# A change to a kernel

A Trainium2 kernel in raw Bass. Each change is traced through the code before it is run; then its result is given, and at the end why.

## The inputs

From the reference program:

~~~python
D_MODEL = 1024
BATCH = 1
SEQ = 128
DEPTH = 1
DEC_BATCH = 1
DEC_SEQ = 512
PAST_LEN = 128
GRID_W = 64
GLA_HEADS = 4
GLA_DK = D_MODEL // 16
GLA_DV = D_MODEL // 8
GLA_WIDTH = GLA_HEADS * GLA_DV
GATE_RANK = 16
GATE_NORM = 16.0
CHUNK = 64
POOL_WINDOWS = (2, 4, 8, 16)
POOL_GROUPS = 4
POOL_WIDTH = D_MODEL // 2
POOL_GC = POOL_WIDTH // POOL_GROUPS
MIX_WIDTH = GLA_WIDTH + POOL_WIDTH
N_EXPERTS = 16
CAPACITY_FACTOR = 2
D_FF_EXPERT = ((8 * D_MODEL // 3 + 127) // 128) * 128
SPLITS = (GLA_HEADS * GLA_DK, GLA_HEADS * GLA_DK, GLA_WIDTH, GLA_WIDTH, GATE_RANK, GATE_RANK, POOL_WIDTH)
IN_COLS = sum(SPLITS)
EPS = 1e-6
kernel_name = "hybrid_gla_pool_ecmoe_diffusion_step"
_drawn_inputs = setup_inputs
def setup_inputs(seed: int = 0) -> dict:
    key = jax.random.key(seed)
    ks = jax.random.split(key, 24)
    f32 = jnp.float32
    D = D_MODEL
    nrm = lambda k, shape, s: jax.random.normal(k, shape, f32) * s
    st_shape = (DEC_BATCH, DEPTH, GLA_HEADS, GLA_DK, GLA_DV)
    return {
        "x_prompt": nrm(ks[0], (BATCH, SEQ, D), 1.0),
        "x_sample": nrm(ks[1], (DEC_BATCH, DEC_SEQ, D), 1.0),
        "state_gla_fwd": nrm(ks[2], st_shape, 1.0),
        "state_gla_bwd": nrm(ks[3], st_shape, 1.0),
        "c": nrm(ks[4], (DEC_BATCH, D), 1.0),
        "c_ctx": nrm(ks[5], (D,), 1.0),
        "norm_mix_g": 1.0 + nrm(ks[6], (DEPTH, D), 0.02),
        "w_ada": nrm(ks[7], (DEPTH, D, 6 * D), 0.5 * D ** -0.5),
        "b_ada": nrm(ks[8], (DEPTH, 6 * D), 0.02),
        "w_in": nrm(ks[9], (DEPTH, D, IN_COLS), D ** -0.5),
        "w_a_up_f": nrm(ks[10], (DEPTH, GATE_RANK, GLA_HEADS * GLA_DK), GATE_RANK ** -0.5),
        "b_a_f": nrm(ks[11], (DEPTH, GLA_HEADS * GLA_DK), 0.1),
        "w_a_up_b": nrm(ks[12], (DEPTH, GATE_RANK, GLA_HEADS * GLA_DK), GATE_RANK ** -0.5),
        "b_a_b": nrm(ks[13], (DEPTH, GLA_HEADS * GLA_DK), 0.1),
        "gla_norm_g": 1.0 + nrm(ks[14], (DEPTH, GLA_DV), 0.02),
        "w_pool": nrm(ks[15], (DEPTH, POOL_GROUPS, POOL_GC, POOL_GC), POOL_GC ** -0.5),
        "pool_scale": 1.0 + nrm(ks[16], (DEPTH, POOL_WIDTH), 0.1),
        "w_out": nrm(ks[17], (DEPTH, MIX_WIDTH, D), MIX_WIDTH ** -0.5),
        "norm_ffn_g": 1.0 + nrm(ks[18], (DEPTH, D), 0.02),
        "w_router": nrm(ks[19], (DEPTH, D, N_EXPERTS), D ** -0.5),
        "w_e_gate": nrm(ks[20], (DEPTH, N_EXPERTS, D, D_FF_EXPERT), D ** -0.5),
        "w_e_up": nrm(ks[21], (DEPTH, N_EXPERTS, D, D_FF_EXPERT), D ** -0.5),
        "w_e_down": nrm(ks[22], (DEPTH, N_EXPERTS, D_FF_EXPERT, D), D_FF_EXPERT ** -0.5),
        "final_norm_g": 1.0 + nrm(ks[23], (D,), 0.02),
    }
def setup_inputs(seed=0):
    import zlib
    import numpy as np
    out = dict(_drawn_inputs(seed))
    spreads = {}
    factors = {'state_gla_fwd': 8.0,
     'state_gla_bwd': 8.0,
     'gla_norm_g': 8.0,
     'norm_ffn_g': 8.0,
     'final_norm_g': 2.905}
    for name, (base, spread) in spreads.items():
        noise = np.random.default_rng([zlib.crc32(name.encode()), seed]).standard_normal(out[name].shape)
        drawn = base * np.exp(spread * noise) if base else spread * noise
        out[name] = __import__('jax').numpy.asarray(drawn.astype(out[name].dtype))
    for name, factor in factors.items():
        out[name] = (out[name] * factor).astype(out[name].dtype)
    return out
~~~

## The kernel

This version passes the check below. Parts that the changes do not touch are left out, as marked.

~~~python
from contextlib import ExitStack
import concourse.bass as bass
from concourse import mybir
F32 = mybir.dt.float32
F32R = mybir.dt.float32r
U32 = mybir.dt.uint32
ALU = mybir.AluOpType
ACT = mybir.ActivationFunctionType
AX_X = mybir.AxisListType.X
P = 128
D = 1024
KD = D // P
L_LAT, L_CTX = 512, 128
T_LAT = L_LAT // P
TILES = T_LAT + 1
NTOK = L_LAT + L_CTX
LAT, CTX = 0, 1
# ... lines 18 to 27 left out
UNIT = 2048
RAW_SLOTS = 11
PRE_RING = 3
SPLIT = 3
# ... lines 32 to 36 left out
RING, EXP_UNIT = 12, 3 * D
EXP_UNITS = 24
ADA_FIRST = 4
ADA_BLOCKS = 6 * D // 512
ADA_ORDER = (0, 2, 1, 3)
PRE = [("ada", b, kh) for b in ADA_ORDER[2:] for kh in range(2)]
WIN_BLOCKS = (0, 512, 1568, 1024)
WIN0 = len(PRE) - 1
# ... lines 45 to 56 stand in the diff
NSPLIT = WIN_UNITS + 4
# ... lines 58 to 66 stand in the diff
    return n - WIN0 if n < ADA0 else WIN_UNITS + n - WOUT0 + 1
def pre_split(n):
    if n < ADA0:
        return (split_count(n) - 1) % SPLIT
    return n - WOUT0
# ... lines 72 to 78 stand in the diff
    order = []
    for ph in range(PHASES):
        order += [(kind, ph, q) for kind in ("gate", "up") for q in range(4)]
    return order + [("down", ph, q) for ph in range(PHASES) for q in range(4)]
BODY = expert_units()
assert len(BODY) == EXP_UNITS and EXP_UNITS % RING == 0
# ... lines 85 to 90 left out
def build(nc, x_prompt, x_sample, state_fwd, state_bwd, c, c_ctx, norm_mix_g, w_ada, b_ada, w_in,
# ... lines 92 to 95 left out
    with ctx:
        base = (nc.sbuf_base + 63) // 64 * 64
        KB = 1024
        RAW = base
        HT = RAW + PRE_RING * UNIT * 4
        ST = HT + 40 * KB
        SPL = RAW + RAW_SLOTS * UNIT * 4
        DR = SPL + 2 * SPLIT * UNIT * 4
        EX = DR + 40 * KB
        L0 = RAW + RING * EXP_UNIT * 4
        assert L0 == DR + 8 * KB
        def at(name, shape, dt, offset):
            return nc.alloc_sbuf_tensor_at(name, shape, dt, offset=offset)
        raw = at("raw", [P, RAW_SLOTS, UNIT], F32, RAW)
        ring = at("ring", [P, RING, EXP_UNIT], F32, RAW)
        w_hi = at("w_hi", [P, SPLIT, UNIT], F32R, SPL)
        w_lo = at("w_lo", [P, SPLIT, UNIT], F32R, SPL + SPLIT * UNIT * 4)
# ... lines 113 to 126 left out
        parts_of = keep("parts_of", [P, 2])
# ... lines 128 to 136 left out
        modrow_at = here[0]
        modrow = keep("modrow", [P, 2, 512])
# ... lines 139 to 148 left out
        gfc = at("gfc", [P, 256], F32, late + 10 * KB)
        x_all = at("x_all", [P, TILES, D], F32, ST)
        zaT = at("zaT", [4 * RANK + 1, NTOK], F32, ST + 20 * KB)
        vecs = at("vecs", [V_ROWS, P], F32, ST + 23 * KB)
        lt = at("lt", [P, TILES, 512], F32, ST)
        S = at("S", [P, 24, HP, DV], F32, ST)
# ... lines 155 to 160 stand in the diff
        w0_hi = at("w0_hi", [P, UNIT], F32R, DR)
        w0_lo = at("w0_lo", [P, UNIT], F32R, DR + 8 * KB)
        junk = at("junk", [P, D], F32, late + 8 * KB)
        hT = at("hT", [P, KD, NTOK], F32, DR + 20 * KB)
        proj = at("proj", [P, TILES, 4, 512], F32, DR)
        mix = at("mix", [P, TILES, 2, KD, P], F32R, DR)
# ... lines 167 to 175 left out
        pT = at("pT", [P, 4, NTOK], F32, HT + 30 * KB)
        ojunk = at("ojunk", [P, P], F32, EX + K_POOL * 4 + 2 * KB)
        mrows = at("mrows", [48, P], F32, EX + K_POOL * 4 + 2560)
        wtmp = at("wtmp", [P, 512], F32, EX + K_POOL * 4)
        xn2 = at("xn2", [P, TILES, D], F32, HT)
        xT = at("xT", [P, KD, P], F32, HT + 20 * KB)
# ... lines 182 to 188 stand in the diff
        sg = at("sg", [P, ROW_TILES, GCOLS], F32, L0 + 6144)
        hid = at("hid", [P, ROW_TILES, GCOLS], F32, L0 + 10368)
        hidT = at("hidT", [P, PHASES, ROW_TILES, DC, TOK], F32, L0 + 14592)
        yab = at("yab", [P, 512], F32, L0 + 23040)
        yc = at("yc", [P, 256], F32, L0 + 25088)
        ycw = at("ycw", [P, D], F32, L0 + 26 * KB)
# ... lines 195 to 226 left out
        psum = ctx.enter_context(nc.psum_tensor("bank", [P, 8, 512], F32))
        bank = [psum[:, n, :] for n in range(8)]
        def last_bank(t):
            b = (0, 2, 4, 6, 0)[t]
            return psum[:, b:b + 2, :].rearrange("p b n -> p (b n)")
        def hT_part(lo, k):
# ... lines 233 to 243 stand in the diff
        def mix_at(m):
            return (m + HEADS) % KD
        def o_bank(t, par):
            b = bank[(0, 1, 2)[t // 2] if par == 0 else (3, 4, 7)[t // 2]]
            return b[:, t % 2 * 256:t % 2 * 256 + 256].rearrange("p (h v) -> p h v", h=HP)
        xs_dram = nc.dram_tensor("xs_dram", (NTOK, D), F32).ap()
        xn2_dram = nc.dram_tensor("xn2_dram", (NTOK, D), F32).ap()
        acc_dram = nc.dram_tensor("acc_dram", (NTOK + TOK - CAP_CTX, D), F32).ap()
        rows_dram = nc.dram_tensor("rows_dram", (3, 2, D), F32).ap()
        def sem(name):
            return ctx.enter_context(nc.semaphore(name))
        vec_in, id_in, const_in, pos_in, w0_in = map(sem, ("vec_in", "id_in", "const_in", "pos_in", "w0_in"))
# ... lines 256 to 263 stand in the diff
        hi_done, lo_done, unit_used = map(sem, ("hi_done", "lo_done", "unit_used"))
        act_step, dve_step, pool_step = map(sem, ("act_step", "dve_step", "pool_step"))
        cleared, pool_turn = sem("cleared"), sem("pool_turn")
        padded = sem("padded")
        vecT_ps, vecT_sb, cond_set, parts_set = map(sem, ("vecT_ps", "vecT_sb", "cond_set", "parts_set"))
        x_pos, x_sq, x_rt, x_norm = map(sem, ("x_pos", "x_sq", "x_rt", "x_norm"))
        xT_act, xT_dve = map(sem, ("xT_act", "xT_dve"))
        mod_row, mod_ps, mod_done, gate_ps, gate_out, gate_in, gatef_sb = map(sem, ("mod_row", "mod_ps", "mod_done", "gate_ps", "gate_out", "gate_in", "gatef_sb"))
        xT_ps, hl_done, hc_done, h_hi, h_lo = map(sem, ("xT_ps", "hl_done", "hc_done", "h_hi", "h_lo"))
        wza_h, wza_l, za_ps, za_sb = map(sem, ("wza_h", "wza_l", "za_ps", "za_sb"))
        la_ps, la_abs, la_exp, la_min, la_ln, la_done = map(sem, ("la_ps", "la_abs", "la_exp", "la_min", "la_ln", "la_done"))
        win_ps, evac_act, evac_dve = map(sem, ("win_ps", "evac_act", "evac_dve"))
        g_s1, g_exp, g_kst, g_attn, g_kstT, g_mask, g_kcopy, g_kv, g_kvs = map(sem, (
            "g_s1", "g_exp", "g_kst", "g_attn", "g_kstT", "g_mask", "g_kcopy", "g_kv", "g_kvs"))
        scan_done, o_ps, o_sq, o_rt, o_n = map(sem, ("scan_done", "o_ps", "o_sq", "o_rt", "o_n"))
        p_ps, p_sb, m_ps, m_hi, m_lo = map(sem, ("p_ps", "p_sb", "m_ps", "m_hi", "m_lo"))
        wo_ps, wo_ev, x2_sq, x2_rt, x2_n = map(sem, ("wo_ps", "wo_ev", "x2_sq", "x2_rt", "x2_n"))
        xt_ps, xt_act, xt_dve, lg_ps, wrt_set, brow_ps, brow_set = map(sem, (
# ... lines 282 to 288 stand in the diff
        silu_done, hid_done, hT_done, y_done, gate_set = map(sem, ("silu_done", "hid_done", "hT_done", "y_done", "gate_set"))
        y_free = sem("y_free")
        f_sq, f_rt, f_done, f_add, own_ps, own_set = map(sem, ("f_sq", "f_rt", "f_done", "f_add", "own_ps", "own_set"))
        def rows(ap):
            return ap.rearrange("(k p) n -> p k n", p=P)
        def pre_source(n):
            kind, b, kh = PRE[n]
            if kind == "ada":
                w, c0 = w_ada[0], b * 512
            elif kind == "win":
                w, c0 = w_in[0], WIN_BLOCKS[b]
            else:
                w, c0 = w_out[0], b * 512
            return rows(w[kh * 512:(kh + 1) * 512, c0:c0 + 512])
# ... lines 303 to 306 left out
                return w_e_down[0, first:EXPERTS][e, cols, :].rearrange("(p c) n -> p c n", c=DC)[:, rows_, :]
            w = (w_e_up if kind == "up" else w_e_gate)[0, first:EXPERTS]
            return w[e, :, cols].rearrange("(p c) n -> p c n", c=CH)[:, rows_, :]
        def ring_unit(j):
            kind, _, q = BODY[j]
# ... lines 312 to 318 stand in the diff
            lo, hi = (0, L_LAT) if s == LAT else (L_LAT, NTOK)
            return dram[lo:hi, :].rearrange("(t p) d -> p t d", p=P)
        def mix_scale(m):
            return vecT[:, V_GGLA:V_GGLA + 1] if m < HEADS else vecT[:, V_PSC + m - HEADS:V_PSC + m - HEADS + 1]
        POOL_MIX, POOL_CTX = ((4, 5), (6, 2), (7, 7), (5, 1)), 4
# ... lines 324 to 326 left out
        def _(sp):
            def load(dst, src, done):
                sp.dma_start(dst, src).then_inc(done, 16)
            for row, v, n in ((V_C, c[0], KD), (V_CCTX, c_ctx, KD), (V_BADA, b_ada[0], 48), (V_GMIX, norm_mix_g[0], KD)):
                load(vecs[row:row + n, :], v.rearrange("(k p) -> k p", p=P), vec_in)
            for q in range(4):
                b, kh = ADA_ORDER[q // 2], q % 2
                load(ada_f[q].rearrange("p (k n) -> p k n", k=4), rows(w_ada[0, kh * 512:(kh + 1) * 512, b * 512:(b + 1) * 512]), ada_in[q])
            load(raw[:, W0_SLOT, :].rearrange("p (k n) -> p k n", k=4), rows(w_in[0, 0:512, WIN_BLOCKS[0]:WIN_BLOCKS[0] + 512]), w0_in)
            for n in range(NPRE):
                if n >= FRONT:
                    last = [q for q in range(n) if pre_slot(q) == pre_slot(n)]
                    if last and PRE[last[-1]][0] == "ada":
                        _, b, kh = PRE[last[-1]]
# ... lines 341 to 349 stand in the diff
                    for h in range(2):
                        sp.dma_start(gfab[64 * h:64 * h + 64, :], b_ada[0:1, 5 * D + 512 * h:5 * D + 512 * h + 512].broadcast_to([64, 512])).then_inc(gate_bias, 16)
                    for q in range(4):
                        sp.dma_start(gfc[32 * q:32 * q + 32, :], b_ada[0:1, 5 * D + 256 * q:5 * D + 256 * q + 256].broadcast_to([32, 256])).then_inc(gate_bias, 16)
                if n == FRONT - 1:
                    load(wza[:, :, :], rows(w_in[0, :, 1536:1568]), small_in)
                    load(wpool[:, :, :], w_pool[0].rearrange("g c d -> c g d"), small_in)
                    load(wrt[:, :, :], rows(w_router[0]), small_in)
                    load(const[:, P:K_COLS], consts[:, P:K_COLS], const_in)
            def expert_load(j, e, first):
                load(ring_unit(j), expert_source(e, first, *BODY[j]), ring_full[EXP_SLOTS[j % RING]])
            def fill(n):
# ... lines 362 to 382 stand in the diff
                else:
                    sp.wait_ge(unit_used, unit(j - RING, 0) + 1)
                expert_load(j, 0, 0)
            with sp.Fori(0, EXPERTS - 1) as i:
                for j in range(EXP_UNITS):
                    sp.wait_ge(unit_used, unit(j - RING + EXP_UNITS, i) + 1)
                    expert_load(j, i, 1)
            sp.wait_ge(unit_used, unit(RING + 1, EXPERTS - 1) + 1)
            sp.wait_ge(scattered, 32 * (EXPERTS - 1))
            for t in range(TILES):
                load(acc_sb[:, t, :], acc_dram[t * P:(t + 1) * P, :], tile_in[t])
            sp.dma_start(fin_g[:, :], final_norm_g.unsqueeze(0).broadcast_to([P, D])).then_inc(fin_in, 16)
            for t in range(TILES):
                sp.wait_ge(f_done, t + 1)
                dst = y_sample[0, t * P:(t + 1) * P, :] if t < T_LAT else y_prompt[0]
                load(dst, acc_sb[:, t, :], out_done)
            sp.wait_ge(out_done, 16 * TILES)
        @block.gpsimd
        def _(pool):
# ... lines 402 to 421 left out
            pool.wait_ge(mod_done, ADA_FIRST + 1)
            pool.dma_start(tile_rows(xs_dram, LAT), x_all[:, 0:T_LAT, :]).then_inc(xs_out, 16)
            pool.wait_ge(xs_out, 16)
            pool.wait_ge(la_done, TILES)
            for direction, st in ((0, state_fwd), (1, state_bwd)):
                t, ch = (0, 0) if direction == 0 else (T_LAT - 1, 1)
                slot = state_slot(t, ch, direction, True)
                for hp in range(HP):
                    pool.dma_start(S[:, slot, hp, :], st[0, 0, 2 * hp:2 * hp + 2].rearrange("a d v -> (a d) v")).then_inc(state_in, 16)
                slot = state_slot(T_LAT, 0 if direction == 0 else 1, direction, True)
                nc.gpsimd.memset(S[:, slot, :, :], 0.0).then_inc(cleared, 1)
            pool.wait_ge(scan_done, HP)
            for direction, out in ((0, out_fwd), (1, out_bwd)):
                slot = state_slot(T_LAT, 1 if direction == 0 else 0, direction, False)
                for hp in range(HP):
                    pool.dma_start(out[0, 0, 2 * hp:2 * hp + 2].rearrange("a d v -> (a d) v"), S[:, slot, hp, :]).then_inc(state_in, 16)
            pool.wait_ge(mod_row, ADA_BLOCKS - 1)
# ... lines 439 to 442 left out
            for st in range(2):
                pool.dma_start(gate_a[:, st, :], rows_dram[0, st:st + 1, :].broadcast_to([P, D])).then_inc(gate_in, 16)
            pool.wait_ge(o_ps, TILES)
            pool.wait_ge(state_in, 16 * 8)
            pool.dma_start(x2[:, 0:T_LAT, :], tile_rows(xs_dram, LAT)).then_inc(x_back, 16)
# ... lines 448 to 454 left out
            for t in range(TILES):
                tok = slice(t * P, (t + 1) * P)
                pool.wait_ge(wo_ev, 2 * t + 2)
                pool.dma_start(acc_dram[tok, :], x2[:, t, :]).then_inc(acc_out, 16)
                if t == 0:
                    pool.dma_start(acc_dram[NTOK:, :], x2[0:TOK - CAP_CTX, t, :]).then_inc(acc_out, 16)
                pool.wait_ge(x2_n, t + 1)
                pool.dma_start(xn2_dram[tok, :], xn2[:, t, :]).then_inc(xn2_out, 16)
            pool.wait_ge(xn2_out, 16 * TILES)
            def gather(t, idx):
# ... lines 465 to 471 stand in the diff
            pool.wait_ge(idx_sb, 2)
            gather(2, idxG[:, 2:3])
            pool.wait_ge(idx_sb, 4)
            nc.gpsimd.memset(ycw[:, :], 0.0).then_inc(padded, 1)
            step(nc.gpsimd.tensor_copy(idx_f[:, :], idxS[:, 2 * EXPERTS - 2:2 * EXPERTS]))
# ... lines 477 to 515 left out
        def _(act):
# ... lines 517 to 524 left out
            def high(u):
                act.wait_ge(raw_full[pre_slot(u)], 16 * (pre_loads(pre_slot(u), u) + 1))
                if pre_split(u) < SPLIT:
                    if slot_user(u) is not None:
                        act.wait_ge(unit_used, split_count(slot_user(u)))
# ... lines 530 to 532 left out
                hi = w_hi[:, pre_split(u), :] if pre_split(u) < SPLIT else w_hix[:, :]
                nc.scalar.copy(hi, raw[:, pre_slot(u), :]).then_inc(hi_done, 1)
# ... lines 535 to 543 left out
            nc.scalar.copy(vecT[:, :], bank[7][:, 0:V_ROWS]).then_inc(vecT_sb, 1)
# ... lines 545 to 553 left out
            def turned(t):
                act.wait_ge(xT_ps, 2 * t + 1)
                nc.scalar.copy(hT[:, 0:4, t * P:(t + 1) * P], bank[2 * (t % 2)][:, :].rearrange("p (k n) -> p k n", k=4)).then_inc(xT_act, 1)
            def mod_rows(b):
                q = place_of(b)
                act.wait_ge(ada_used, ada_count(b, 1))
                if q >= 2:
                    act.wait_ge(mod_ps, q - 1)
                nc.scalar.copy(modrow[:, q % 2, :], ada_bank(b)[:, :]).then_inc(mod_row, 1)
            def high_row(k):
                act.wait_ge(hl_done, k + 1)
                act.wait_ge(hc_done, k + 1)
                nc.scalar.copy(hT_part(0, k), hT[:, k, :]).then_inc(h_hi, 1)
# ... lines 567 to 572 left out
            mod_rows(0)
# ... lines 574 to 576 left out
            nc.scalar.copy(w0_hi[:, :], raw[:, W0_SLOT, :]).then_inc(w0_h, 1)
            mod_rows(2)
# ... lines 579 to 583 left out
            nc.scalar.copy(wza_hi[:, :, 0:2 * RANK], wza[:, :, :]).then_inc(wza_h, 1)
            nc.scalar.copy(wza_both[:, :, 0:2 * RANK], wza[:, :, :]).then_inc(wza_h, 1)
            mod_rows(1)
            high(WIN0 + 1)
            mod_rows(3)
# ... lines 589 to 592 left out
            for b in range(4):
# ... lines 594 to 606 left out
                for t in range(TILES) if b == 3 else range(0, TILES, 2):
                    if t < TILES - 1:
                        act.wait_ge(win_ps, (TILES - 1) * b + t + 1)
                    else:
                        act.wait_ge(unit_used, split_count(WIN0 + 2 * b + 1))
# ... lines 612 to 622 left out
            for t in range(TILES):
# ... lines 624 to 628 left out
                nc.scalar.copy(kst[:, t % 2], bank[6][:, :].rearrange("p (c t) -> p c t", c=4)).then_inc(g_kcopy, 1)
                mod_rows(ADA_FIRST + t)
# ... lines 631 to 633 left out
                for ch in range(2):
                    act.wait_ge(g_kv, 2 * t + ch + 1)
                    kv = bank[7 - ch][:, :].rearrange("p (a h v) -> p a h v", a=2, h=HP)
                    for direction in range(2):
                        slot = state_slot(t, ch, direction, False)
                        nc.scalar.copy(S[:, slot], kv[:, direction]).then_inc(g_kvs, 1)
                if t == TILES - 1:
                    mod_rows(9)
                    high(WOUT0)
            for t in range(TILES):
                act.wait_ge(p_ps, t + 1)
                nc.scalar.copy(pT[:, :, t * P:(t + 1) * P], bank[5 + t % 2][:, :].rearrange("p (g t) -> p g t", g=4)).then_inc(p_sb, 1)
# ... lines 646 to 657 left out
                    for h in range(HEADS):
                        nc.scalar.activation(ojunk[:, :], o_bank(t, h % 2)[:, h // 2, :], ACT.Square,
                                             accum_out=ss[:, t * HEADS + h:t * HEADS + h + 1]).then_inc(o_sq, 1)
                        act.wait_ge(o_sq, t * HEADS + h + 1)
                cols = slice(tiles[0] * HEADS, tiles[-1] * HEADS + HEADS)
                nc.scalar.activation(rstd[:, cols], ss[:, cols], ACT.Sqrt, bias=eps[:, :], scale=1.0 / DV).then_inc(o_rt, 1)
# ... lines 664 to 669 stand in the diff
            o_squares((2, 3))
            o_squares((4,))
            mix_high(HEAD_MIX, HEAD_CTX, HEADS + 1)
            high(WOUT0 + 3)
            def square_row(t):
                act.wait_ge(wo_ev, 2 * t + 2)
# ... lines 676 to 678 left out
            def turned_row(t, q):
# ... lines 680 to 682 left out
                nc.scalar.copy(xT[:, 4 * q:4 * q + 4, :], bank[4 + q][:, :].rearrange("p (k n) -> p k n", k=4)).then_inc(xt_act, 1)
# ... lines 684 to 692 left out
            turned_row(T_LAT - 1, 0)
            exps(T_LAT - 1)
            nc.scalar.activation(rstd[:, TILES:TILES + 1], eps[:, :], ACT.Sqrt).then_inc(primed, 1)
            square_row(T_LAT)
            act.wait_ge(x2_rc, 1)
            nc.scalar.activation(xn2[:, T_LAT, :], x2[:, T_LAT, :], ACT.Copy, scale=rstd[:, T_LAT:TILES]).then_inc(x2_n, 1)
# ... lines 699 to 713 stand in the diff
                    silu(ph, i)
            nc.scalar.activation(rstd[:, TILES:TILES + 1], eps[:, :], ACT.Sqrt).then_inc(f_sq, 1)
            act.wait_ge(f_sq, 1)
            for t in range(TILES):
                if t < T_LAT:
                    act.wait_ge(f_add, t + 1)
# ... lines 720 to 726 left out
        def _(dve):
# ... lines 728 to 737 left out
            def low(u):
                dve.wait_ge(hi_done, split_count(u))
                hi, lo = (w_hi[:, pre_split(u), :], w_lo[:, pre_split(u), :]) if pre_split(u) < SPLIT else (w_hix[:, :], w_lox[:, :])
                nc.vector.tensor_tensor(lo, raw[:, pre_slot(u), :], hi, ALU.subtract).then_inc(lo_done, 1)
# ... lines 742 to 754 left out
            def mod_columns(b):
                at_ = place_of(b)
                dve.wait_ge(mod_ps, at_ + 1)
                if at_ >= 1:
                    dve.wait_ge(mod_done, at_ + (b >= ADA_FIRST))
                q = turn_bank(b)[:, :].rearrange("p (q j r) -> p q r j", q=4, j=4)[:, :, 0:2, :]
                bias = vecT[:, V_BADA + 4 * b:V_BADA + 4 * b + 4].unsqueeze(2).broadcast_to([P, 4, 2])
# ... lines 762 to 764 left out
            nc.vector.tensor_copy(pos_sel[:, :, :], ident[0:8, 0:8].unsqueeze(2).broadcast_to([8, 8, GRID_W])).then_inc(pos_set, 1)
            nc.vector.reduce_sum(parts_of[:, :], ident.rearrange("p (j r) -> p r j", j=4)[:, 0:2, :], AX_X).then_inc(parts_set, 1)
            def scale_rows(half):
                ks = slice(4 * half, 4 * half + 4)
                dve.wait_ge(mod_done, 2 * half + 2)
                gm = vecT[:, V_GMIX + 4 * half:V_GMIX + 4 * half + 4].unsqueeze(2).broadcast_to([P, 4, 2])
# ... lines 771 to 774 left out
                else:
                    dve.wait_ge(mod_done, ADA_FIRST + 1)
            def modulated(k):
                for s, lo, hi, done in ((LAT, 0, L_LAT, hl_done), (CTX, L_LAT, NTOK, hc_done)):
# ... lines 779 to 798 left out
            nc.vector.tensor_tensor(w0_lo[:, :], raw[:, W0_SLOT, :], w0_hi[:, :], ALU.subtract).then_inc(w0_l, 1)
# ... lines 800 to 848 left out
            def gla_decays(t):
# ... lines 850 to 865 left out
                for a in range(2):
                    ins = nc.vector.tensor_tensor(kss[:, a].rearrange("p h (c t) -> p (h c) t", c=2),
                                                  kis[:, a].rearrange("p h (c t) -> p (h c) t", c=2),
                                                  dec[:, t, a].rearrange("p h c -> p (h c)").unsqueeze(2).broadcast_to([P, 4, CHUNK]), ALU.mult)
# ... lines 870 to 873 left out
            def scores(t):
                dve.wait_ge(g_attn, t + 1)
                masks = const[:, K_TRIF:K_TRIF + 2 * P].rearrange("p (a t) -> p a t", a=2).unsqueeze(2).broadcast_to([P, 2, HP, P])
# ... lines 877 to 899 left out
            for t in range(TILES):
                if t + 1 < TILES:
                    gla_decays(t + 1)
                if t >= 1:
                    mod_columns(ADA_FIRST + t - 1)
# ... lines 905 to 913 left out
            mod_columns(ADA_FIRST + TILES - 1)
            mod_columns(9)
            gf = vecT[:, V_GFFN:V_GFFN + KD].unsqueeze(2).broadcast_to([P, KD, 2])
            dve.wait_ge(mod_done, ADA_SPLIT + 1)
            nc.vector.scalar_tensor_tensor(out=scaleF[:, :, :], in0=modT[:, 32:40, :], scalar=1.0, in1=gf, op0=ALU.add, op1=ALU.mult).then_inc(mod_done, 1)
            low(WOUT0)
            dve.wait_ge(g_kvs, 4 * TILES)
            chunks = [(t, ch) for t in range(T_LAT) for ch in range(2)]
            for b in reversed(chunks[2:]):
# ... lines 923 to 926 left out
                elif b == (T_LAT - 1, 0):
# ... lines 928 to 941 left out
            def o_norm(tiles, pair):
# ... lines 943 to 945 left out
                for t in tiles:
                    dve.wait_ge(evac_act, 9 + t + 1)
                    for par in range(2):
                        r = rstd[:, t * HEADS:(t + 1) * HEADS].rearrange("p (h q) -> p h q", q=2)[:, :, par].unsqueeze(2).broadcast_to([P, HP, DV])
# ... lines 950 to 953 left out
            low(WOUT0 + 1)
            low(WOUT0 + 2)
# ... lines 956 to 958 left out
            dve.wait_ge(mod_done, ADA_SPLIT + 2)
            for st in (LAT, CTX):
                nc.vector.tensor_tensor(wrtS[:, st], wrt[:, :, :], scaleF[:, :, st].unsqueeze(2).broadcast_to([P, KD, EXPERTS]), ALU.mult).then_inc(wrt_set, 1)
            low(WOUT0 + 3)
# ... lines 963 to 966 left out
            def residual(t, half):
                cols = slice(half * 512, half * 512 + 512)
                if t < T_LAT:
                    dve.wait_ge(wo_ps, 2 * t + half + 1)
                else:
                    dve.wait_ge(unit_used, split_count(WOUT0 + 2 * half + 1))
                step(nc.vector.tensor_tensor(wtmp[:, :], bank[2 * (t % 2) + half][:, :], gate_a[:, CTX if t == T_LAT else LAT, cols], ALU.mult))
                nc.vector.tensor_tensor(x2[:, t, cols], x2[:, t, cols], wtmp[:, :], ALU.add).then_inc(wo_ev, 1)
                dve.wait_ge(wo_ev, 2 * t + half + 1)
# ... lines 976 to 1017 left out
            for r in range(CAP_LAT // 8):
# ... lines 1019 to 1021 left out
                if r == 2:
                    dve.wait_ge(x2_rt, TILES)
                    nc.vector.reciprocal(rstd[:, T_LAT:TILES], rstd[:, T_LAT:TILES]).then_inc(x2_rc, 1)
# ... lines 1025 to 1028 left out
            def slot_rows(out, slots, n, q, scalar, add):
                return nc.vector.scalar_tensor_tensor(out=out, in0=slots.unsqueeze(1).broadcast_to([EXPERTS, q, n]), scalar=scalar,
                                                      in1=qtab[:, 0:q].unsqueeze(2).broadcast_to([EXPERTS, q, n]), op0=ALU.mult, op1=add)
# ... lines 1032 to 1050 left out
            nc.vector.tensor_copy(rowsW[:, 0, :].rearrange("e (h s) -> e h s", h=2), gv[:, 0:CAP_LAT].unsqueeze(1).broadcast_to([EXPERTS, 2, CAP_LAT])).then_inc(topk, 1)
            nc.vector.tensor_copy(quarters(rowsW[:, 1, :])[:, :, 0:CAP_CTX], gv[:, CAP_LAT:SLOTS].unsqueeze(1).broadcast_to([EXPERTS, 4, CAP_CTX])).then_inc(topk, 1)
# ... lines 1053 to 1062 left out
            def rows_in(i, first):
                if not first:
                    dve.wait_ge(unit_used, unit(15, i) - EXP_UNITS + 1)
                for t in range(ROW_TILES):
                    dve.wait_ge(xg_in[t], 16 * i + 16)
                    nc.vector.transpose(xe[:, t], xg[:, t, :].rearrange("p (r c) -> p c r", c=CH)).then_inc(xe_t, 1)
                    st = LAT if t < 2 else CTX
                    dve.wait_ge(xe_t, 3 * i + t + 1)
                    nc.vector.tensor_tensor(xe[:, t], xe[:, t], mtab[:, 2 + st, :].unsqueeze(2).broadcast_to([P, CH, TOK]), ALU.mult).then_inc(xe_m, 1)
                    dve.wait_ge(xe_m, 3 * i + t + 1)
                    nc.vector.tensor_tensor(xe[:, t], xe[:, t], mtab[:, st, :].unsqueeze(2).broadcast_to([P, CH, TOK]), ALU.add).then_inc(xe_done, 1)
            def activated(ph, i):
                dve.wait_ge(silu_done, 2 * i + ph + 2)
                dve.wait_ge(unit_used, unit(8 * ph + 7, i) + 1)
# ... lines 1077 to 1081 left out
            def weigh(i, last):
                dve.wait_ge(unit_used, unit(EXP_UNITS - 1, i) + 1)
# ... lines 1084 to 1103 left out
            dve.wait_ge(gate_bias, 96)
# ... lines 1105 to 1134 left out
        def _(pe):
# ... lines 1136 to 1139 left out
            def split_ready(u):
                pe.wait_ge(hi_done, split_count(u))
                pe.wait_ge(lo_done, split_count(u))
            def parts(u, k):
                if pre_split(u) == SPLIT:
                    return [w[:, :].rearrange("p (k n) -> p k n", k=k) for w in (w_hix, w_lox)]
                a = pre_split(u)
# ... lines 1147 to 1155 left out
            def spread(out, w, kh):
                for k in range(4):
                    last = nc.tensor.matmul(out[32 * k:32 * k + 32, :], cond[:, 4 * kh + k, :], w[:, k, :], start=kh == 0, stop=kh == 1)
                return last
            def ada(b, kh):
                p = place_of(b)
                if kh == 0:
                    if b >= ADA_FIRST:
                        pe.wait_ge(mod_done, b)
                    elif p >= 2:
                        pe.wait_ge(mod_row, p - 1)
                    elif p == 1:
                        pe.wait_ge(x_row, 2)
                if p < 2:
                    pe.wait_ge(ada_in[2 * p + kh], 16)
                    w = ada_f[2 * p + kh]
# ... lines 1172 to 1178 stand in the diff
                pe.wait_ge(mod_row, p + 1)
                if 1 <= p < ADA_FIRST:
                    pe.wait_ge(mod_done, p)
                for j in range(4):
                    last = nc.tensor.transpose(turn_bank(b)[:, j * P:(j + 1) * P], modrow[:, p % 2, j * P:(j + 1) * P], ident)
                last.then_inc(mod_ps, 1)
# ... lines 1185 to 1197 left out
            ada(0, 0)
            ada(0, 1)
            turn_tile(0)
            ada(2, 0)
# ... lines 1202 to 1204 left out
            ada(2, 1)
# ... lines 1206 to 1209 left out
            def decay_rows(kk):
                if kk == 0:
                    pe.wait_ge(wza_h, 2)
                    pe.wait_ge(wza_l, 1)
                    pe.wait_ge(mod_row, ADA_FIRST)
# ... lines 1215 to 1227 left out
            def first_block(kk, wh, wl):
                pe.wait_ge(h_hi, kk + 1)
                pe.wait_ge(h_lo, kk + 1)
                for t in range(TILES):
                    tok = slice(t * P, (t + 1) * P)
                    last = product(bank[t][:, :], hT_part(0, kk)[:, tok], hT_part(1, kk)[:, tok], wh[:, kk % 4, :], wl[:, kk % 4, :], kk == 0, kk == KD - 1)
                    if kk == KD - 1:
                        last.then_inc(win_ps if t < TILES - 1 else unit_used, 1)
# ... lines 1236 to 1240 left out
            ada(1, 0)
            ada(1, 1)
            ada(3, 0)
            ada(3, 1)
# ... lines 1245 to 1254 left out
            for b in range(1, 4):
                for kh in range(2):
# ... lines 1257 to 1259 left out
                    for t in range(TILES):
# ... lines 1261 to 1269 left out
                        if t == TILES - 1:
                            last.then_inc(unit_used, 1)
                        elif kh == 1:
# ... lines 1273 to 1319 left out
            for t in range(TILES):
# ... lines 1321 to 1323 left out
                for kh in range(2):
                    ada(ADA_FIRST + t, kh)
                gla_3(t)
                if t == TILES - 1:
                    for kh in range(2):
                        ada(9, kh)
                ada_turn(ADA_FIRST + t)
            pe.wait_ge(g_mask, TILES)
            pe.wait_ge(g_kvs, 4 * TILES)
            for t in range(TILES):
                if t >= 2:
                    pe.wait_ge(p_sb, t - 1)
                for g in range(4):
                    last = nc.tensor.matmul(bank[5 + t % 2][:, g * P:(g + 1) * P], proj[:, t, 2, g * P:(g + 1) * P],
                                            pool_mat(g, CTX if t == T_LAT else LAT), start=True, stop=True)
# ... lines 1339 to 1341 left out
            pe.wait_ge(mod_done, ADA_FIRST + TILES + 2)
# ... lines 1343 to 1348 left out
            pe.wait_ge(mod_done, ADA_SPLIT + 2)
            nc.tensor.transpose(bank[6][0:48, 0:P], modT[:, 16:40, :].rearrange("p k s -> p (k s)"), ident).then_inc(mod_ps, 1)
            def o_rows(t):
                for hp in range(HP):
# ... lines 1353 to 1355 left out
                    for a in range(2):
                        for ch in range(2):
                            tok = slice(ch * CHUNK, (ch + 1) * CHUNK)
                            for par in range(2):
                                r = slice(par * DK, par * DK + DK)
# ... lines 1361 to 1367 stand in the diff
            o_rows(2)
            o_rows(3)
            o_rows(4)
            def mixed(t, half, kh, ks):
                u = WOUT0 + 2 * half + kh
# ... lines 1373 to 1376 left out
                if t >= 2 and start and ks[0] == 0:
                    pe.wait_ge(wo_ev, 2 * (t - 2) + half + 1)
# ... lines 1379 to 1383 left out
                if ks[-1] == 3:
                    if t == TILES - 1:
                        last.then_inc(unit_used, 1)
                    elif not start:
                        last.then_inc(wo_ps, 1)
# ... lines 1389 to 1399 left out
            def logits(t):
                st = CTX if t == T_LAT else LAT
# ... lines 1402 to 1405 left out
                    pe.wait_ge(xt_act, t + 1)
                    pe.wait_ge(xt_dve, t + 1)
                else:
                    pe.wait_ge(xt_act, t + 2)
                out = bank[7][:, t * EXPERTS:(t + 1) * EXPERTS]
# ... lines 1411 to 1424 stand in the diff
            mixed(0, 0, 1, every)
            pe.wait_ge(o_n, T_LAT)
            for m, b in HEAD_MIX:
                if b == 7:
                    pe.wait_ge(o_n, TILES)
# ... lines 1430 to 1437 left out
            pe.wait_ge(mod_done, ADA_SPLIT + 1)
# ... lines 1439 to 1454 left out
            logits(T_LAT - 1)
            mixed(T_LAT, 0, 1, range(2, 4))
            pe.wait_ge(r_pr, T_LAT)
            for t in range(T_LAT):
                last = nc.tensor.transpose(bank[6][0:EXPERTS, t * P:(t + 1) * P], pr[:, t, :], ident)
# ... lines 1460 to 1471 stand in the diff
                return nc.tensor.transpose(out, table, ident[0:EXPERTS, 0:EXPERTS])
            pe.wait_ge(topk, 2)
            for t in range(2):
                last = turn_table(bank[4][:, t * EXPERTS:(t + 1) * EXPERTS], rowsG[:, t, :])
            last.then_inc(idx_ps, 1)
            pe.wait_ge(topk, 4)
            turn_table(bank[1][:, 0:EXPERTS], rowsG[:, 2, :]).then_inc(idx_ps, 1)
            pe.wait_ge(topk, 10)
            for a, table in enumerate((rowsS, rowsW)):
                for t in range(2):
# ... lines 1482 to 1488 stand in the diff
            last.then_inc(gate_ps, 1)
            for q in range(4):
                last = nc.tensor.matmul(bank[7][32 * q:32 * q + 32, 0:256], parts_of[:, CTX:CTX + 1].broadcast_to([P, 32]),
                                        gate_row[:, q // 2, q % 2 * 256:q % 2 * 256 + 256], start=True, stop=True)
            last.then_inc(gate_ps, 1)
            def loaded(j, i):
                pe.wait_ge(ring_full[EXP_SLOTS[j % RING]], ring_need(j, i))
            def into(j, t):
                kind, ph, q = BODY[j]
                w = ring_unit(j)
                b = t if kind == "gate" else ROW_TILES + t
                for n, c in enumerate(parts_in(kind, q)):
# ... lines 1501 to 1503 left out
            def down(j, i):
# ... lines 1505 to 1514 left out
                last.then_inc(unit_used, 1)
            def expert(i, first):
                if first:
                    for t in range(ROW_TILES):
                        pe.wait_ge(xe_done, t + 1)
                        for j in range(4):
# ... lines 1521 to 1523 left out
                            if t == ROW_TILES - 1:
                                last.then_inc(unit_used, 1)
                    pe.wait_ge(idx_sb, 4)
                for j, (kind, ph, q) in enumerate(BODY):
                    if first and j < 4:
                        continue
                    if q == 0:
                        if kind == "gate":
                            pe.wait_ge(silu_done, 2 * i + ph + 1)
                        elif kind == "up":
# ... lines 1534 to 1546 left out
                    last.then_inc(unit_used, 1)
# ... lines 1548 to 1567 left out
_INS = ["x_prompt", "x_sample", "state_gla_fwd", "state_gla_bwd", "c", "c_ctx", "norm_mix_g", "w_ada", "b_ada", "w_in",
# ... lines 1569 to 1571 left out
def shape_constants():
# ... lines 1573 to 1579 left out
    for g, w in enumerate(POOLS):
        for s, seg in ((LAT, GRID_W), (CTX, L_CTX)):
# ... lines 1582 to 1609 left out
~~~

## The check

Each version is built for the chip and then run in the instruction-level simulator with its race detector on. The run must end, and the outputs must be finite and agree with the reference within bounds. A version can fail by a data race, a semaphore race, a deadlock, NaN or inf, wrong values, a read of memory that it has not written, or a refusal by the build. The simulator fills memory that was never written with NaN and refuses most reads of bytes that still belong to an earlier tile.

## Change 1, to the kernel above

~~~diff
--- before.py
+++ after.py
@@ -45,12 +45,14 @@
 PRE += [("win", b, kh) for b in range(4) for kh in range(2)][1:]
 ADA0 = len(PRE)
 ADA_SPLIT = ADA_BLOCKS - 2
-PRE += [("ada", b, kh) for b in range(ADA_FIRST, ADA_SPLIT) for kh in range(2)]
+PRE += [("ada", b, kh) for b in range(ADA_FIRST, ADA_BLOCKS) for kh in range(2)]
 WOUT0 = len(PRE)
 PRE += [("wout", b, kh) for b in range(2) for kh in range(2)]
 NPRE = len(PRE)
 FRONT_SLOTS = (0, 1, 6, 7)
 FRONT = len(FRONT_SLOTS)
+SPLIT_SLOTS = (3, 4, 5, 8, 9, 10)
+LATE_PLACES = (0, 1, 2, 3, 4, 5, 0, 1, 2, 4, 5, 1, 2)
 POS_BANKS = (4, 6, 2, 3)
 W0_SLOT = 2
 WIN_UNITS = 7
@@ -58,9 +60,15 @@
 def place_of(b):
     return ADA_ORDER.index(b) if b < ADA_FIRST else b
 def pre_slot(n):
-    return FRONT_SLOTS[n] if n < FRONT else (n - FRONT) % PRE_RING
+    if n < FRONT:
+        return FRONT_SLOTS[n]
+    if ADA0 + PRE_RING <= n < WOUT0:
+        return SPLIT_SLOTS[LATE_PLACES[n - ADA0 - PRE_RING]]
+    return (n - (FRONT if n < WOUT0 else WOUT0 - (ADA0 - FRONT))) % PRE_RING
 def pre_loads(slot, n):
     return sum(pre_slot(q) == slot for q in range(n))
+def split_user(slot):
+    return [n for n in range(ADA0) if PRE[n][0] == "win" and pre_split(n) == SPLIT_SLOTS.index(slot) % SPLIT][-1]
 def pre_last(slot):
     return [q for q in range(NPRE) if pre_slot(q) == slot][-1]
 def split_count(n):
@@ -72,7 +80,7 @@
 def slot_user(n):
     users = [q for q in range(n) if PRE[q][0] != "ada" and pre_split(q) == pre_split(n)]
     return users[-1] if users else None
-EXP_SLOTS = (0, 1, 8, 9, 10, 4, 7, 5, 6, 2, 3, 11)
+EXP_SLOTS = (0, 1, 8, 9, 10, 11, 4, 7, 5, 6, 2, 3)
 V_C, V_CCTX, V_BADA, V_GMIX, V_GFFN, V_GGLA, V_PSC, V_ROWS = 0, 8, 16, 64, 72, 80, 81, 85
 K_ID, K_TRIF, K_TRIB, K_POOL, K_COLS = 0, 128, 256, 384, 384 + 8 * 128
 def expert_units():
@@ -155,6 +163,7 @@
         x2 = at("x2", [P, TILES, D], F32, ST)
         xn = at("xn", [P, TILES, D], F32, DR)
         ada_f = [at(f"ada_f{q}", [P, UNIT], F32, SPL + (q % 2 * SPLIT + q // 2) * UNIT * 4) for q in range(4)]
+        ada_l = [at(f"ada_l{q}", [P, UNIT], F32, SPL + q * UNIT * 4) for q in range(2 * SPLIT)]
         pos_col = at("pos_col", [P, 512], F32, SPL + 40 * KB)
         pos_row = at("pos_row", [8, 512], F32, SPL + 42 * KB)
         pos_sel = at("pos_sel", [8, 8, GRID_W], F32, SPL + 44 * KB)
@@ -182,7 +191,6 @@
         w_hix = at("w_hix", [P, UNIT], F32R, HT + 24 * KB)
         w_lox = at("w_lox", [P, UNIT], F32R, HT + 32 * KB)
         wrtS = at("wrtS", [P, 2, KD, EXPERTS], F32, wza_at)
-        ada_raw = at("ada_raw", [P, 4, UNIT], F32, DR)
         gate_row = at("gate_row", [P, 2, 512], F32, modrow_at)
         xg = at("xg", [P, ROW_TILES, 256], F32, L0)
         xe = at("xe", [P, ROW_TILES, CH, TOK], F32, L0 + 3 * KB)
@@ -233,11 +241,16 @@
             return hT_split[:, k // 4, lo, k % 4, :]
         def ada_unit(b):
             return b - 1 if b < ADA_FIRST else ADA0 + 2 * (b - ADA_FIRST)
+        def pre_place(n):
+            slot = pre_slot(n)
+            return ada_l[SPLIT_SLOTS.index(slot)] if slot in SPLIT_SLOTS else raw[:, slot, :]
         def ada_count(b, kh):
             return 2 * place_of(b) + kh + 1
         def ada_bank(b):
             if b < ADA_FIRST:
                 return bank[5 + place_of(b) % 2]
+            if b >= ADA_SPLIT:
+                return bank[3 if b == ADA_SPLIT else 0]
             return bank[1 + 2 * (b % 2)]
         def turn_bank(b):
             return bank[7] if b < ADA_FIRST else ada_bank(b)
@@ -256,8 +269,8 @@
         pos_set, pos_ps, x_row, ada_used, scaled, w0_h, w0_l = map(sem, ("pos_set", "pos_ps", "x_row", "ada_used", "scaled", "w0_h", "w0_l"))
         tile_in = [sem(f"tile_in{t}") for t in range(TILES)]
         small_in, up_in, state_in, xs_out, x_back, fin_in = map(sem, ("small_in", "up_in", "state_in", "xs_out", "x_back", "fin_in"))
-        raw_full = {n: sem(f"raw_full{n}") for n in sorted({pre_slot(n) for n in range(NPRE)})}
-        ring_full = [sem(f"ring_full{n}") for n in range(RING)]
+        raw_full = [sem(f"raw_full{n}") for n in range(RING)]
+        ring_full = raw_full
         xg_in = [sem(f"xg_in{t}") for t in range(ROW_TILES)]
         acc_out, xn2_out, scattered, out_done, mod_in, q_set = map(sem, (
             "acc_out", "xn2_out", "scattered", "out_done", "mod_in", "q_set"))
@@ -282,7 +295,7 @@
             "xt_ps", "xt_act", "xt_dve", "lg_ps", "wrt_set", "brow_ps", "brow_set"))
         r_sub, r_exp, r_pr, r_prT = map(sem, ("r_sub", "r_exp", "r_pr", "r_prT"))
         ada_in = [sem(f"ada_in{q}") for q in range(4)]
-        gate_bias, grow_ps, grow_sb, x2_rc = map(sem, ("gate_bias", "grow_ps", "grow_sb", "x2_rc"))
+        gate_bias, x2_rc = map(sem, ("gate_bias", "x2_rc"))
         primed = sem("primed")
         topk, idx_ps, idx_sb = map(sem, ("topk", "idx_ps", "idx_sb"))
         xe_t, xe_m, xe_done = map(sem, ("xe_t", "xe_m", "xe_done"))
@@ -312,7 +325,7 @@
             n, w = len(parts_in(kind, q)), D if kind == "down" else PHASE
             return ring[:, EXP_SLOTS[j % RING], 0:n * w].rearrange("p (c n) -> p c n", c=n)
         def ring_need(j, i):
-            return 16 * (j // RING + 1) + i * (16 * (EXP_UNITS // RING))
+            return 16 * (pre_loads(EXP_SLOTS[j % RING], NPRE) + j // RING + 1) + i * (16 * (EXP_UNITS // RING))
         def unit(j, i):
             return NSPLIT + j + i * EXP_UNITS
         def tile_rows(dram, s):
@@ -341,9 +354,11 @@
                         sp.wait_ge(ada_used, ada_count(b, kh))
                     elif last:
                         sp.wait_ge(lo_done, split_count(last[-1]))
+                    elif pre_slot(n) in SPLIT_SLOTS:
+                        sp.wait_ge(unit_used, split_count(split_user(pre_slot(n))))
                     else:
                         sp.wait_ge(w0_l, 1)
-                load(raw[:, pre_slot(n), :].rearrange("p (k n) -> p k n", k=4), pre_source(n),
+                load(pre_place(n).rearrange("p (k n) -> p k n", k=4), pre_source(n),
                      raw_full[pre_slot(n)])
                 if n == WOUT0:
                     sp.wait_ge(g_s1, TILES)
@@ -362,21 +377,14 @@
                 if n < 2:
                     sp.wait_ge(lo_done, split_count(max(pre_last(n), pre_last(n + 1))))
                 elif n == 2:
-                    sp.wait_ge(wo_ps, 2 * T_LAT)
-                    for q in range(4):
-                        b, kh = divmod(q, 2)
-                        c0 = (ADA_SPLIT + b) * 512
-                        load(ada_raw[:, (q + 2) % 4, :].rearrange("p (k n) -> p k n", k=4), rows(w_ada[0, kh * 512:(kh + 1) * 512, c0:c0 + 512]), ada_in[q])
                     sp.wait_ge(unit_used, NSPLIT)
-                elif n == 7:
+                elif n == 8:
                     sp.wait_ge(x2_n, TILES)
                     sp.wait_ge(acc_out, 16 * (TILES + 1))
-                elif n == 9:
+                elif n == 10:
                     sp.wait_ge(xn2_out, 16 * TILES)
                     sp.wait_ge(xt_ps, 2 * TILES)
                     sp.wait_ge(lg_ps, TILES)
-                elif n == 11:
-                    sp.wait_ge(grow_ps, 2)
             for j in range(EXP_UNITS):
                 if j < RING:
                     fill(j)
@@ -465,7 +473,7 @@
                 nc.gpsimd.indirect_dma_start(
                     out=xg[:, t, :], out_offset=None, in_=xn2_dram.rearrange("t (q n) -> (t q) n", q=4),
                     in_offset=bass.IndirectOffsetOnAxis(ap=idx, axis=0)).then_inc(xg_in[t], 16)
-            pool.wait_ge(grow_ps, 2)
+            pool.wait_ge(unit_used, NSPLIT)
             pool.wait_ge(idx_sb, 1)
             gather(0, idxG[:, 0:1])
             gather(1, idxG[:, 1:2])
@@ -664,6 +672,8 @@
             mix_high(POOL_MIX, POOL_CTX, 0)
             act.wait_ge(mod_ps, ADA_BLOCKS - 1)
             nc.scalar.copy(mrows[:, :], bank[6][0:48, 0:P]).then_inc(mod_row, 1)
+            mod_rows(ADA_SPLIT)
+            mod_rows(ADA_SPLIT + 1)
             o_squares((0, 1))
             high(WOUT0 + 1)
             high(WOUT0 + 2)
@@ -699,15 +709,10 @@
             turned_row(T_LAT, 0)
             turned_row(T_LAT, 1)
             exps(T_LAT)
-            def gate_rows(h):
-                act.wait_ge(grow_ps, h + 1)
-                nc.scalar.copy(gate_row[:, h, :], bank[2 + h][:, :]).then_inc(grow_sb, 1)
             def silu(ph, i):
                 act.wait_ge(unit_used, unit(8 * ph + 3, i) + 1)
                 act.wait_ge(hid_done, 2 * i + ph + 1)
                 nc.scalar.activation(sg[:, :, :], psum[:, 0:ROW_TILES, 0:GCOLS], ACT.Silu).then_inc(silu_done, 1)
-            for h in range(2):
-                gate_rows(h)
             act.sem_inc(silu_done, 1)
             with act.Fori(0, EXPERTS) as i:
                 for ph in range(PHASES):
@@ -1172,7 +1177,7 @@
                 else:
                     n = ada_unit(b) + kh
                     pe.wait_ge(raw_full[pre_slot(n)], 16 * (pre_loads(pre_slot(n), n) + 1))
-                    w = raw[:, pre_slot(n), :]
+                    w = pre_place(n)
                 spread(ada_bank(b), w.rearrange("p (k n) -> p k n", k=4), kh).then_inc(ada_used, 1)
             def ada_turn(b):
                 p = place_of(b)
@@ -1361,7 +1366,11 @@
                                 last = nc.tensor.matmul(o_bank(t, par)[tok, hp, :], qdec[r, t, 2 * a + hp, tok],
                                                         S[r, state_slot(t, ch, a, True), hp, :], start=False, stop=a == 1)
                 last.then_inc(o_ps, 1)
+            for b in range(ADA_SPLIT, ADA_BLOCKS):
+                for kh in range(2):
+                    ada(b, kh)
             pe.wait_ge(scan_done, HP)
+            pe.wait_ge(mod_row, ADA_BLOCKS + 1)
             o_rows(0)
             o_rows(1)
             pe.wait_ge(m_lo, 2 * HEADS)
@@ -1411,14 +1420,6 @@
                 for k in range(KD):
                     nc.tensor.matmul(out, xT[:, k, :], wrtS[:, st, k, :], start=k == 0, stop=False)
                 nc.tensor.matmul(out, ident[0:2, st:st + 1].broadcast_to([2, P]), brow[:, :], start=False, stop=True).then_inc(lg_ps, 1)
-            def gate_rows(b, kh):
-                pe.wait_ge(ada_in[2 * b + kh], 32)
-                if kh == 0:
-                    pe.wait_ge(wo_ev, 2 * (T_LAT - 1) + b + 1)
-                w = ada_raw[:, (2 * b + kh + 2) % 4, :].rearrange("p (k n) -> p k n", k=4)
-                last = spread(bank[2 + b], w, kh)
-                if kh == 1:
-                    last.then_inc(grow_ps, 1)
             every = range(4)
             pe.wait_ge(o_n, 2)
             pe.wait_ge(m_hi, 2 * HEADS)
@@ -1460,12 +1461,8 @@
             last.then_inc(r_prT, 1)
             mixed(T_LAT, 1, 0, every)
             mixed(T_LAT, 1, 1, every)
-            gate_rows(0, 0)
-            gate_rows(0, 1)
             turn_row(T_LAT)
-            gate_rows(1, 0)
             logits(T_LAT)
-            gate_rows(1, 1)
             pe.wait_ge(r_pr, TILES)
             nc.tensor.transpose(bank[7][0:EXPERTS, P:2 * P], pr[:, T_LAT, :], ident).then_inc(r_prT, 1)
             def turn_table(out, table):
@@ -1482,7 +1479,6 @@
                     k = 1 + 2 * a + t
                     last = turn_table(bank[5][:, k * EXPERTS:(k + 1) * EXPERTS], table[:, t, :])
             last.then_inc(idx_ps, 1)
-            pe.wait_ge(grow_sb, 2)
             pe.wait_ge(parts_set, 1)
             for h in range(2):
                 last = nc.tensor.matmul(bank[6][64 * h:64 * h + 64, :], parts_of[:, LAT:LAT + 1].broadcast_to([P, 64]), gate_row[:, h, :], start=True, stop=True)
~~~

### Trace

1. The hunks in order.
- PRE: ada blocks 10 and 11 join the unit list.
- New SPLIT_SLOTS, LATE_PLACES, `pre_slot`, `split_user`; EXP_SLOTS reordered.
- `ada_l[0..5]` alias `w_hi`/`w_lo`; `ada_raw` removed; `pre_place` added.
- `ada_bank`: block 10 to bank 3, block 11 to bank 0.
- `ring_full = raw_full`, 12 semaphores; `ring_need` adds `pre_loads`; `grow_ps`, `grow_sb` removed.
- SP: wait on `unit_used` before a late slot's first load; `fill` thresholds move to 8 and 10; the `grow_ps` wait goes.
- Pool: gather waits on `unit_used` instead of `grow_ps`.
- ACT: `mod_rows(10)`, `mod_rows(11)` added, `gate_rows` removed.
- PE: `ada` reads `pre_place`; `ada(10..11)` before `o_rows`; new `mod_row` wait; `gate_rows` and its waits removed.

2. Indices. PRE starts with 4 ada units, WIN0 = 3, win units n = 4..10, ADA0 = 11, ada units n = 11..26, WOUT0 = 27, NPRE = 31. `pre_slot`: n = 4..13 give 0,1,2,0,1,2,0,1,2,0; n = 14..26 give 3,4,5,8,9,10,3,4,5,9,10,4,5 (13 entries for 13 units); n = 27..30 give (n − 20) % 3 = 1,2,0,1. As `ada_l` indices: n=14..19 use 0..5, n=20,21,22 use 0,1,2, n=23,24 use 4,5, n=25,26 use 1,2.

3. First loads into `ada_l`: is the split buffer free? `pre_split` for n = 4..10 is 0,1,2,0,1,2,0, so `split_user` is n=10, 8, 9 for splits 0, 1, 2, with counts 7, 5, 6. n=14 and 17 wait `unit_used` ≥ 7, n=15 and 18 ≥ 5, n=16 and 19 ≥ 6. PE's increment follows its reads of both halves, which follow ACT's and DVE's writes. The chain is complete.

4. Reloads wait on `ada_used`: n=20 after n=14 (block 5, kh 1) needs 12; n=23 after n=18 needs 16; n=25 after n=21 (block 9, kh 0) needs 19; n=26 needs 20. Each semaphore has one load in flight, and PE's wait `16 * (pre_loads + 1)` counts correctly, e.g. 48 for n=25 on slot 4. The wout loads: n=27 follows n=11, n=28 n=12, n=29 n=13 (all ada waits), n=30 waits `lo_done` ≥ 8.

5. Do the wout splits overwrite `ada_l` while PE still needs it? `high(27)` writes `w_hi[:, 0]` = `ada_l[0]`, last filled by n=20 (block 8, kh 1). ACT runs it after `mod_rows(9)`, which waited `ada_used` ≥ 20. `low(27)` writes `ada_l[3]`, last n=17, behind `hi_done`. Blocks 10 and 11 sit in `ada_l[4,5,1,2]`; `high(28)` and `high(29)` come after `mod_rows(11)` with `ada_used` ≥ 24, and the lows follow `hi_done`. LATE_PLACES avoids 0 and 3 for exactly these units.

6. Deadlock? SP issues n=23..26 before n=27; n=26 needs `ada(9, 1)`, which needs only n=21, 22 and `mod_done` ≥ 9. ACT's `high(27)` then gets its load. `ada(10, 0)` waits `mod_done` ≥ 10, `ada(11, 0)` ≥ 11; PE has passed `mod_done` ≥ 12 already. ACT's `mod_rows(10)` needs `ada_used` ≥ 22 and `mod_ps` ≥ 9, `mod_rows(11)` needs 24 and 10; PE supplies these before its wait on `mod_row` ≥ 13. Count of `mod_row`: ten `mod_rows`, one `mrows` copy, two new: 13. No cycle appears.

7. Banks 3 and 0 for the new products. Bank 3 last held odd ada blocks, finally block 9 and its turn, read by `mod_columns(9)`; PE passed `mod_done` ≥ 12 after that. Earlier uses of bank 0 in the gla stage are in lines left out; PE has passed `g_mask` ≥ 5 and `g_kvs` ≥ 20. Afterwards `o_rows` writes banks 0 and 3 only behind `mod_row` ≥ 13. `spread` sets `start` per quadrant as before. While ACT reads bank 3, PE writes bank 0: different banks.

8. `modrow` as `gate_row`. Block 10 goes to half 0, block 11 to half 1, the same bytes `gate_rows(h)` filled. Earlier readers: `ada_turn(8)` and `ada_turn(9)`; ACT waited `mod_ps` ≥ 11 just before, which covers both. Do other readers exist? Pool has `wait_ge(mod_row, ADA_BLOCKS - 1)` followed by lines left out; value 11 is the `mrows` copy, and what it sends is not printed. The rows for `gate_a` come through `rows_dram`, written with `gate_out` in lines left out too. The final PE reads of `gate_row` are ordered by PE's wait `mod_row` ≥ 13, replacing `grow_sb`. The read name differs from the write name at one address; both cover identical bytes, and the printed lines show no intervening writer.

9. Ring geometry. Ring slot s spans 12s..12s+12 KiB: slots 0,1 the raw ring (0–24), HT 24–64, ST 64–88+, SPL 88–136, DR from 136, L0 at 144. New order: j=2..5 use slots 8,9,10,11 (96–144), behind `unit_used` ≥ NSPLIT = 11, the last wout unit. Slot 11 covers `w_lo` tail and DR 0–8 KiB, part of `mix`, read last by `mixed`, all complete at 11. Is `x2` at 64–84 touched? Slots 5, 6 come at j=8, 9, behind `x2_n` and `acc_out`; slots 2, 3 (`xn2`, `xT`, 24–48) at j=10, 11 behind their three waits. Each slot keeps its guard.

10. Shared semaphores. Pre loads per slot: slot 0 has n=0,4,7,10,13,29 (6); slot 1 has n=1,5,8,11,27,30 (6); slot 2 has 4; slot 3: 2; 4: 3; 5: 3; 6, 7, 8: 1; 9, 10: 2; 11: 0. `ring_need(0,0)` = 112; `ring_need(12,0)` = 128; trip i adds 32. Can a ring load's increments meet a pre wait? j=0,1 wait `lo_done` for `max(pre_last)`: 30 for both, count 11, after all `high` waits. Later ring loads wait `unit_used` ≥ 11, after every `ada`. Each earlier value was waited for in full first.

11. Removed waits. Pool's gather writes `xg` at L0 = DR+8 KiB, inside `mix`; `unit_used` ≥ 11 orders it after the last `mixed`. `gate_rows` on PE also waited `wo_ev` ≥ 7, 8, freeing banks 2 and 3. The next writers of those banks are expert products, behind `topk` and `xe_done`, which DVE raises after routing of every tile; `residual` waits on its own `wo_ev`. ACT's removed copies guarded nothing else printed. The dropped `wo_ps` wait in `fill` is implied by `unit_used` ≥ 11 on PE.

12. Weighing. No certain fault was found. The riskiest new access is ACT's and DVE's overwrite of `ada_l[1,2,4,5]` by the wout splits, closed by `act.wait_ge(ada_used, ada_count(b, 1))` in `mod_rows(11)`; next are the bank 0 write and the aliased names, which partly depend on lines left out. The version is expected to pass.

Verdict before the run: it passes the check (chance of passing: 70 in 100).

### Result

The version read memory that it had not written, or went out of bounds.

~~~text
RuntimeError: Attempt to read data for sbuf tensor gate_row_121 (id: 78) accessed memory that's potentially conflicting with
  - modrow_68 (line 116, 
~~~

## Trying a fix

The message names a read of `gate_row` whose bytes may belong to `modrow`; it is cut inside the `modrow` entry. Step 8 saw the two names but took them for harmless. `gate_row` is a second tensor placed at `modrow_at`. The change removes its only printed writer, the ACT copy in `gate_rows(h)`, and has `mod_rows(10)` and `mod_rows(11)` write halves 0 and 1 of `modrow` instead. The closing PE matmuls still read `gate_row[:, h, :]` and `gate_row[:, q // 2, ...]`, a tensor that nothing printed writes any more. The repair has to make these reads name the tensor that was written. Binding the name `gate_row` to `modrow` mends both matmul loops at once and keeps the new data path. The new `ada_l` views are both filled and read through `pre_place`, so they lack this slip.

~~~diff
--- before.py
+++ after.py
@@ -192,5 +192,5 @@
         w_lox = at("w_lox", [P, UNIT], F32R, HT + 32 * KB)
         wrtS = at("wrtS", [P, 2, KD, EXPERTS], F32, wza_at)
-        gate_row = at("gate_row", [P, 2, 512], F32, modrow_at)
+        gate_row = modrow
         xg = at("xg", [P, ROW_TILES, 256], F32, L0)
         xe = at("xe", [P, ROW_TILES, CH, TOK], F32, L0 + 3 * KB)
~~~

Shape, dtype and address of the two tensors are equal, so both matmul loops read blocks 10 and 11 as ACT wrote them. PE's wait for `mod_row` at 13 orders the reads after those writes. No count, wait or byte of space changes. The remaining risk is a second fault that this one hid: the expert phase, with its shared `raw_full` counts and new slot order, may not have run yet. The printed arithmetic supports it, so a pass is likely. Chance of passing: 84 in 100.

The patched version passed the check.

The run confirms that reads under the name `modrow` are accepted, and the whole version passes the simulator's check; it was not run on a chip. The patch only quiets the check: address, bytes and waits are unchanged, so the engines do the same work as before. It gives up no overlap and no part of the change. `modrow_at` now has no printed use; whether its line could go depends on the lines left out.

## Why change 1 failed

The rule that decides the case comes from the description of the check: most reads of bytes that still belong to an earlier tile are refused, here even though a wait orders the read after the write of those bytes. In the passing kernel ACT's `nc.scalar.copy(gate_row[:, h, :], bank[2 + h][:, :])` put the bytes under the name that PE reads, and `grow_sb` ordered the two.

By the printed code only the checker objects: both tensors have shape `[P, 2, 512]` at one address, and `pe.wait_ge(mod_row, ADA_BLOCKS + 1)` (13) orders the copies before the reads. A chip run of either version: not run.

The trace in hindsight. Step 8 reached the place and dismissed it: "The read name differs from the write name at one address; both cover identical bytes, and the printed lines show no intervening writer." It assumed that the simulator judges a read by address and ordering alone, against the description of the check. With the write gone and the reads kept, the refusal does not depend on the schedule.

Step 11 weighed ACT's removed copies only as guards and did not count them as the writes that `gate_row` needed. Step 12 ranked "the aliased names" last and tied them partly to lines left out, although the deciding lines are printed. The patched version passed with the slots, semaphore counts and waits of the change untouched, so no second fault stood behind this one in the check.

To carry over. When a change removes or moves the write to a tensor that is placed over another at a fixed address, list each remaining read and check that the last write of its bytes before it goes under that same name. For most reads, correct bytes written under the other name do not satisfy the simulator.
